# A change to a kernel

A Trainium2 kernel in raw Bass. Each change is traced through the code before it is run; then its result is given, and at the end why.

## The inputs

From the reference program:

~~~python
D_MODEL = 1024
BATCH = 1
SEQ = 256
DEPTH = 1
GRID_W = 64
CTX_LEN = 256
EPS = 1e-6
DN_HEADS = 4
DN_DK = 128
DN_DV = 128
DN_KEY = DN_HEADS * DN_DK
DN_VAL = DN_HEADS * DN_DV
DN_CONV = 3
CHUNK = 64
SC_WIDTH = 512
SC_CONV = 3
FN_GROUPS = 4
FN_GROUP_DIM = 128
FN_WIDTH = FN_GROUPS * FN_GROUP_DIM
N_BRANCH = 3
D_FF = ((8 * D_MODEL // 3 + 255) // 256) * 256
IN_SIZES = (2 * DN_KEY + DN_VAL, DN_VAL, 4 * DN_HEADS, 3 * SC_WIDTH, FN_WIDTH)
N_IN = 2 * DN_KEY + DN_VAL + DN_VAL + 4 * DN_HEADS + 3 * SC_WIDTH + FN_WIDTH
DEPTH_2 = 2
HEAD_DIM = 64
ROPE_BASE = 10000.0
CHUNK_2 = 128
D_RET = D_MODEL // 2
D_MLSTM = D_MODEL // 2
H_RET = D_RET // HEAD_DIM
H_MLSTM = D_MLSTM // HEAD_DIM
CONV_W = 3
AB_IN = 4 * D_RET + 4 * D_MLSTM + 4 * H_MLSTM
AB_SPLITS = tuple(int(s) for s in np.cumsum([D_RET] * 4 + [D_MLSTM] * 4))
H_ATTN = D_MODEL // HEAD_DIM
H_KV = 4
GQA_G = H_ATTN // H_KV
WINDOW = 128
BLK = 128
ATTN_IN = D_MODEL + 2 * H_KV * HEAD_DIM
def setup_inputs(seed=0):
    out = dict(first_inputs(seed))
    for name, value in second_inputs(seed + 1).items():
        if name != "x":
            out[name + "_2"] = value
    return out
def setup_inputs(seed=0):
    import zlib
    import numpy as np
    out = dict(_drawn_inputs(seed))
    spreads = {}
    factors = {'ctx': 12.032,
     'c_ctx': 20.693,
     'norm1_g': 6.198,
     'dn_a_log': 2.978,
     'dn_onorm_g': 35.307,
     'b_gate': 8.0,
     'norm2_g': 8.0,
     'final_g': 2.683,
     'norm_w_2': 5.555,
     'ret_norm_w_2': 8.0,
     'mlstm_conv_b_2': 64.0,
     'mlstm_norm_w_2': 46.26,
     'attn_q_norm_w_2': 21.458,
     'attn_k_norm_w_2': 8.0,
     'attn_sink_2': 8.0}
    for name, (base, spread) in spreads.items():
        noise = np.random.default_rng([zlib.crc32(name.encode()), seed]).standard_normal(out[name].shape)
        drawn = base * np.exp(spread * noise) if base else spread * noise
        out[name] = jnp.asarray(drawn.astype(out[name].dtype))
    for name, factor in factors.items():
        out[name] = (out[name] * factor).astype(out[name].dtype)
    return out
~~~

## The kernel

This version passes the check below. Parts that the changes do not touch are left out, as marked.

~~~python
import numpy as np
import concourse.bass as bass
import concourse.mybir as mybir
F32 = mybir.dt.float32
F32R = mybir.dt.float32r
ALU = mybir.AluOpType
ACT = mybir.ActivationFunctionType
AX = mybir.AxisListType
P = 128
D = 1024
KD = D // P
L = 256
T = 2 * L
CH = 128
NC = T // CH
GRID = 64
FF = ((8 * D // 3 + 255) // 256) * 256
KF = FF // P
BANKS = 8
RAW = 3
SLOT = KD * 256
SPLIT = 3
GROUPS = ((0, 8), (8, 8), (16, 6))
MODS = 3 * 24
MODS_FIRST = 9
EPS = 1e-6
BIG = 1e30
LV = 7
SMALL = {}
_n = 0
for _name, _w in (("cvec", 32), ("bmod", 144), ("gain", 48), ("fing", 8), ("bgate", 24), ("dconv", 36),
                  ("sconv", 12), ("onorm", 1), ("alog", 1), ("dtb", 1), ("eps", 1), ("eps64", 1), ("lgp", 8), ("lgb", 16),
                  ("mconv", 24), ("mcb", 8), ("gateb", 1), ("gatef", 1), ("retn", 4), ("mn", 4), ("qnw", 1), ("knw", 1),
                  ("sink", 16), ("poscol", 2), ("pick", 2)):
    SMALL[_name] = (_n, _n + _w)
    _n += _w
NSMALL = _n
def _columns(parts):
    at, n = {}, 0
    for name, w in parts:
        at[name] = (n, n + w)
        n += w
    return at, n
CALL, NCALL = _columns((("ident", P), ("mean_d", P), ("ones", P), ("mean_128", P), ("mean_64", P), ("big_f", P),
                        ("big_b", P)))
# ... lines 46 to 49 left out
def sprinkled(nm, j):
    return {"1": (2, 4, 8, 10, 14, 18, 20), "2": (2,)}.get(nm, ()).count(j)
ALL_POOL = ("z", "scc", "sx", "sb", "fn", "mg", "mv", "mo")
def make_plan():
    tile, chunks, entries, entry_of, fences = {}, [], [], {}, []
    def add(*key):
        tile[key] = len(tile)
    def chunk(name, i):
        chunks.append({"name": name, "i": i, "last": None, "entries": []})
    def direct(keys):
        for key in keys:
            add(*key)
        chunks[-1]["last"] = len(tile) - 1
    def entry(words, keys):
        c = chunks[-1]
        off = sum(entries[e]["words"] for e in c["entries"])
        c["entries"].append(len(entries))
        for key in keys:
            entry_of[key] = len(entries)
        by = 1 if keys[0][0] in ALL_POOL else len(entries) % 2
        nth = sum(e["by"] == by for e in entries) + 1
        entries.append({"chunk": len(chunks) - 1, "off": off, "words": words, "by": by, "nth": nth})
    def split(name, i, keys, words=KD * P):
        chunk(name, i)
        for key in keys:
            add(*key)
            entry(words, [key])
            entries[-1]["last"] = len(tile) - 1
    def load(name, i, keys):
        chunk(name, i)
        for key in keys:
            entry(KD * P, [key])
    def use(keys):
        for key in keys:
            add(*key)
            entries[entry_of[key]]["last"] = len(tile) - 1
    def by_token(name, i, keys):
        chunk(name, i)
        for key in keys:
            add(*key)
        for _ in range(2):
            entry(KD // 2 * 256, keys)
            entries[-1]["last"] = len(tile) - 1
    def fence():
        fences.append(len(entries))
    mods = [0]
    def mod(count=1):
        for _ in range(count):
            n = mods[0]
            if n < MODS:
                chunk("mod", n)
                direct([("modrow", n)])
            if 0 < n <= MODS:
                add("modcol", n - 1)
            mods[0] += 1
    def norm(name):
        add("ss", name)
    def ffn(name, early=None):
        for g, (k0, nk) in enumerate(GROUPS):
            if g == 2 and early:
                norm(early)
            for j in range(k0, k0 + nk):
                if j == 0:
# ... lines 113 to 307 left out
    ffn("2")
    return tile, chunks, entries, entry_of, fences + [len(entries)]
def build(nc, dram, out):
    tile, chunks, entries, entry_of, fences = make_plan()
    base = -(-nc.sbuf_base // 128) * 128
    limit = (nc.sbuf_usable_end - base) // 4
    words = [0]
    def sb(name, shape, at=None, dt=F32):
        n = int(np.prod(shape[1:]))
        start = words[0] if at is None else at
        assert start + n <= limit, (name, start + n, limit)
        if at is None:
            words[0] += n
        return nc.alloc_sbuf_tensor_at(name, list(shape), dt, offset=base + 4 * start)
    raw = [sb(f"raw{i}", [P, SLOT]) for i in range(RAW)]
    wh = [sb(f"wh{i}", [P, KD * P], dt=F32R) for i in range(SPLIT)]
    wl = [sb(f"wl{i}", [P, KD * P], dt=F32R) for i in range(SPLIT)]
    small = sb("small", [P, NSMALL + (-NSMALL) % 8])
    call = sb("const_all", [P, NCALL])
    phase_at = words[0]
    c1 = sb("const_1", [P, NC1])
    words[0] = phase_at + max(NC1, NC2)
    modrow_at = words[0]
    modrow = sb("modrow", [P, 2, 256])
    mods = sb("mods", [P, 3, 48, 2])
    coef = sb("coef", [P, 6, KD, 2])
    tiny_at = words[0]
    tiny = sb("tiny", [P, 320])
    spare = words[0]
    words[0] += 512
    rstd = sb("rstd", [P, T])
    res_c = sb("res_c", [P, KD, L])
    res_l = sb("res_l", [P, KD, L])
# ... lines 341 to 344 left out
    def S(name):
        a, b = SMALL[name]
        return small[:, a:b]
    def CA(name):
        a, b = CALL[name]
        return call[:, a:b]
    def K1(name):
        a, b = C1[name]
        return c1[:, a:b]
    ident = CA("ident")
    sqh = sb("sqh", [P, KD, T], h_at)
# ... lines 356 to 375 left out
    DB = ("A", "Tm", "TT", "X", "Y", "vb", "kd")
    B = {name: sb("d_" + name, [P, 2, 4, CH], a2 + 1024 * i) for i, name in enumerate(DB)}
# ... lines 378 to 386 left out
    RM = sb("RM", [P, T], h_at - 4096 + 1024)
    GT = sb("GT", [P, NC, P], h_at - 4096 + 1536)
# ... lines 389 to 403 left out
    QD = sb("QD", [P, 2, 4, P], arena + 18432 + 1024)
# ... lines 405 to 426 left out
    CN = sb("CN", [P, 2, 4, 65], arena + 6144)
# ... lines 428 to 439 left out
    PTa = sb("PTa", [P, 2, 2, NC, P], arena + 17408)
    asq = sb("asq", [P, 2, T], arena + 19456)
    ars = sb("ars", [P, 2, T], arena + 20480)
    artmp = sb("artmp", [P, 2, L], arena + 21504)
    rq = sb("rq", [P, KD, 4], tiny_at + 64)
    tin4 = sb("tin4", [P, 3, 16], tiny_at)
    def K2(name):
        a, b = C2[name]
        return c2[:, a:b]
    ps = nc.alloc_psum_tensor("ps", [P, BANKS, 512], F32)
    psum_full = nc.alloc_semaphore("psum_full")
    bank_free = [nc.alloc_semaphore(f"bank_free{i}") for i in range(BANKS)]
    landed = [nc.alloc_semaphore(f"landed{i}") for i in range(RAW)]
    hi_ready = nc.alloc_semaphore("hi_ready")
    lo_ready = [nc.alloc_semaphore("lo_dve"), nc.alloc_semaphore("lo_pool")]
    act_own = nc.alloc_semaphore("act_own")
    dve_own = nc.alloc_semaphore("dve_own")
    pool_own = nc.alloc_semaphore("pool_own")
    named = {}
    def sem(name):
        if name not in named:
            named[name] = nc.alloc_semaphore(name)
        return named[name]
    def full(eng, *key):
        eng.wait_ge(psum_full, tile[key] + 1)
    def evacuated(eng, *key):
        eng.wait_ge(bank_free[tile[key] % BANKS], tile[key] // BANKS + 1)
    def bank(*key):
        return ps[:, tile[key] % BANKS, :]
    def free(ins, *key):
        ins.then_inc(bank_free[tile[key] % BANKS], 1)
    def chunk_landed(eng, n):
        eng.wait_ge(landed[n % RAW], 16 * (n // RAW + 1))
    def entry_split(eng, e):
        eng.wait_ge(lo_ready[entries[e]["by"]], entries[e]["nth"])
    def part(e):
        x = entries[e]
        return raw[x["chunk"] % RAW][:, x["off"]:x["off"] + x["words"]]
    def splitter(one):
        done = [0]
        def ahead(*key, depth=SPLIT):
            e = entry_of[key]
            stop = min(e + depth, min(f for f in fences if f > e))
            while done[0] < stop:
                one(done[0])
                done[0] += 1
        return ahead
    own = {"act": 0, "dve": 0, "pool": 0}
    def linker(eng, who, s):
        def link(ins):
            own[who] += 1
            ins.then_inc(s, 1)
            eng.wait_ge(s, own[who])
        return link
    def chunk_of(s):
        return (s, (1, 0, 3, 2)[s])
    def vbf(i):
        return B["vb"][:, i].rearrange("p a b -> p (a b)")
    def softplus_act(act, link, name, r, midway=None):
        act.wait_ge(sem(name + "_x"), 1)
        link(nc.scalar.activation(r[:, 1, :], r[:, 0, :], ACT.Abs))
        nc.scalar.activation(r[:, 1, :], r[:, 1, :], ACT.Exp, scale=-1.0).then_inc(sem(name + "_e"), 1)
        if midway:
            midway()
        act.wait_ge(sem(name + "_w"), 1)
        nc.scalar.activation(r[:, 3, :], r[:, 2, :], ACT.Ln).then_inc(sem(name + "_ln"), 1)
    def softplus_dve(dve, link, name, r, tmp):
        V = nc.vector
        dve.wait_ge(sem(name + "_e"), 1)
        V.tensor_scalar(r[:, 2, :], r[:, 1, :], 1.0, None, ALU.add).then_inc(sem(name + "_w"), 1)
        dve.wait_ge(sem(name + "_ln"), 1)
        link(V.tensor_scalar(r[:, 2, :], r[:, 2, :], 1.0, None, ALU.subtract))
        link(V.tensor_scalar(tmp, r[:, 2, :], 5e-8, None, ALU.max))
        link(V.reciprocal(tmp, tmp))
        link(V.tensor_tensor(r[:, 3, :], r[:, 3, :], tmp, ALU.mult))
        link(V.tensor_tensor(r[:, 3, :], r[:, 3, :], r[:, 1, :], ALU.mult))
        link(V.scalar_tensor_tensor(tmp, r[:, 2, :], 0.0, r[:, 1, :], ALU.is_equal, ALU.mult))
        link(V.tensor_tensor(r[:, 3, :], r[:, 3, :], tmp, ALU.add))
    def scan_dve(dve, src, dst, op, start, done):
        V = nc.vector
        for d in range(2):
            rr = slice(32 * d, 32 * d + 32)
            turn = 1 if d == 0 else -1
            for c in range(NC):
                tk = slice(CH * c, CH * c + CH)
                ins = V.tensor_tensor_scan(dst[rr, tk][:, ::turn], CA("ones")[rr, :], src[rr, tk][:, ::turn], start,
                                           ALU.mult, op)
        ins.then_inc(sem(done), 1)
        dve.wait_ge(sem(done), 1)
    HALF = (slice(0, 64), slice(64, P))
    block_cm = nc.Block()
    block = block_cm.__enter__()
    @block.sync
    def _(sp):
        sp.dma_start(small[:, 0:NSMALL], dram["small"]).then_inc(sem("small_in"), 16)
        sp.dma_start(call[:], dram["const_all"]).then_inc(sem("small_in"), 16)
        sp.dma_start(res_c[:], dram["ctx"]).then_inc(sem("x_in"), 16)
        sp.dma_start(res_l[:], dram["x"]).then_inc(sem("x_in"), 16)
        for n, ch in enumerate(chunks):
            if n >= RAW:
                old = chunks[n - RAW]
                if old["last"] is not None:
                    sp.wait_ge(psum_full, old["last"] + 1)
                for e in old["entries"]:
                    entry_split(sp, e)
            src = dram[ch["name"]][ch["i"]]
            sp.dma_start(raw[n % RAW][:, 0:src.shape[1]], src).then_inc(landed[n % RAW], 16)
            if n == MODS_FIRST + 4:
                sp.dma_start(c1[:], dram["const_1"]).then_inc(sem("c1_in"), 16)
            if (ch["name"], ch["i"]) == ("ffn_in0", 0):
                full(sp, "ydn", KD - 1)
                sp.dma_start(res_c[:], dram["ctx_2"]).then_inc(sem("ctx2_in"), 16)
                sp.dma_start(c2[:], dram["const_2"]).then_inc(sem("ctx2_in"), 16)
            if (ch["name"], ch["i"]) == ("w_at", 0):
                full(sp, "fo1", 3 * KD - 1)
                sp.dma_start(window[:], dram["window"]).then_inc(sem("window_in"), 16)
        evacuated(sp, "fo2", 3 * KD - 1)
        sp.dma_start(out, res_l[:]).then_inc(sem("stored"), 16)
        sp.wait_ge(sem("stored"), 16)
    @block.gpsimd
    def _(pool):
        link = linker(pool, "pool", pool_own)
        def lo(e):
            if entries[e]["by"]:
                pool.wait_ge(hi_ready, e + 1)
                nc.gpsimd.tensor_tensor(wl[e % SPLIT][:, 0:entries[e]["words"]], part(e),
                                        wh[e % SPLIT][:, 0:entries[e]["words"]].bitcast(F32),
                                        ALU.subtract).then_inc(lo_ready[1], 1)
# ... lines 568 to 601 left out
    def _(pe):
# ... lines 603 to 605 left out
        def begin(*key):
            t = tile[key]
            assert t == nexts[0], (key, t, nexts[0])
            nexts[0] += 1
            if t >= BANKS:
                pe.wait_ge(bank_free[t % BANKS], t // BANKS)
            return ps[:, t % BANKS, :]
        def close(ins):
            ins.then_inc(psum_full, 1)
        def slot(name, i):
            while chunks[chunk_no[0]]["last"] is None:
                chunk_no[0] += 1
            n = chunk_no[0]
            assert (chunks[n]["name"], chunks[n]["i"]) == (name, i), (chunks[n], name, i)
            chunk_no[0] += 1
            chunk_landed(pe, n)
            return raw[n % RAW]
        def dense(key, xh, xl, nk, cols, before=None):
            e = entry_of[key]
            entry_split(pe, e)
            b = begin(*key)
            for k in range(nk):
                if before:
                    before(k)
                w = slice(P * k, P * k + P)
                nc.tensor.matmul(b[:, cols], wh[e % SPLIT][:, w], xh(k), start=(k == 0), stop=False)
                nc.tensor.matmul(b[:, cols], wh[e % SPLIT][:, w], xl(k), start=False, stop=False)
                ins = nc.tensor.matmul(b[:, cols], wl[e % SPLIT][:, w], xh(k), start=False, stop=(k == nk - 1))
            close(ins)
# ... lines 635 to 650 left out
        def plain(key, w, rhs, nk, cols):
            b = begin(*key)
            for k in range(nk):
                ins = nc.tensor.matmul(b[:, 0:cols], w(k), rhs(k), start=(k == 0), stop=(k == nk - 1))
            close(ins)
        ALL, LAT = slice(0, T), slice(L, T)
        def hdense(key, cols, first=None):
            out_cols = ALL if cols == ALL else slice(0, L)
            dense(key, lambda k: h_hi[:, k, cols], lambda k: h_lo[:, k, cols], KD, out_cols,
                  (lambda k: pe.wait_ge(sem(first + "_h"), k + 1)) if first else None)
        modn = [0]
        def mod_one():
            n = modn[0]
            modn[0] += 1
            if n == 0:
                pe.wait_ge(sem("cst_ready"), 1)
            if n < MODS:
                w = slot("mod", n)
                b = begin("modrow", n)
                for k in range(KD):
                    j = k % 4
                    o = SMALL["cvec"][0] + 16 * min(n // 24, 1) + 2 * k
                    ins = nc.tensor.matmul(b[32 * j:32 * j + 32, 0:256], small[:, o:o + 32],
                                           w[:, 256 * k:256 * k + 256], start=(k < 4), stop=(k >= 4),
                                           skip_group_check=True)
                close(ins)
            if 0 < n <= MODS:
                evacuated(pe, "modrow", n - 1)
                b = begin("modcol", n - 1)
                for i in range(2):
                    ins = nc.tensor.matmul(b[:, 2 * i:2 * i + 2], modrow[:, (n - 1) % 2, P * i:P * i + P], S("pick"),
                                           start=True, stop=True)
                close(ins)
        def mod(count=1):
            for _ in range(count):
                mod_one()
        def square_sum(name, k, cols, src=sqh):
            t = tile["ss", name]
            if k == 0:
                pe.wait_ge(bank_free[t % BANKS], t // BANKS)
            pe.wait_ge(sem(name + "_sq"), k + 1)
            ins = nc.tensor.matmul(ps[:, t % BANKS, cols], CA("mean_d"), src[:, k, cols], start=(k == 0),
                                   stop=(k == KD - 1))
            if k == KD - 1:
                begin("ss", name)
                close(ins)
        def norm(name, cols):
            for k in range(KD):
                square_sum(name, k, cols)
        def behind(name, m, cols, src=sqh):
            if m >= 2:
                square_sum(name, m - 2, cols, src)
            if m == KD - 1:
                square_sum(name, m - 1, cols, src)
                square_sum(name, m, cols, src)
# ... lines 706 to 720 left out
        def hdense_pair(keys, name):
            dense_pair(keys, lambda k: h_hi[:, k, :], lambda k: h_lo[:, k, :], ALL, name)
# ... lines 723 to 938 left out
        def turn(what, src):
            for c in range(NC):
                b = begin(what, c)
                for i in range(4):
                    ins = nc.tensor.transpose(b[:, P * i:P * i + P], src[:, i, CH * c:CH * c + CH], ident)
                close(ins)
# ... lines 945 to 951 left out
        def scores(what, key, c):
            b = [begin(what, key, e) for e in range(2)]
            tk = slice(CH * c, CH * c + CH)
            for t in range(4):
                for e, h in enumerate(HALF):
                    ins = nc.tensor.matmul(b[e][:, P * t:P * t + P], lk[h, t, tk], lq[h, t, tk], start=True, stop=True)
                    if t == 3:
                        close(ins)
# ... lines 960 to 1083 left out
        def query_sums(i):
            pe.wait_ge(sem("q_sq"), i + 1)
            b = begin("aqss", i)
            for qt in range(2):
                ins = nc.tensor.matmul(b[:, 2 * qt:2 * qt + 2], asq[:, i % 2, P * qt:P * qt + P],
                                       CA("mean_64")[:, 0:P:64], start=True, stop=True)
            close(ins)
            evacuated(pe, "aq", i)
            close(nc.tensor.matmul(begin("aqsw", i)[:, 0:L], K2("swap"), aq[:, i, :], start=True, stop=True))
# ... lines 1093 to 1137 left out
    def _(act):
        link = linker(act, "act", act_own)
        A = nc.scalar.activation
        eps = S("eps")
        modn = [0]
        def hi(e):
            x = entries[e]
            if x["off"] == 0:
                chunk_landed(act, x["chunk"])
            if e >= SPLIT:
                act.wait_ge(psum_full, entries[e - SPLIT]["last"] + 1)
            A(wh[e % SPLIT][:, 0:x["words"]], part(e), ACT.Copy).then_inc(hi_ready, 1)
        ahead = splitter(hi)
        def mod(count=1):
            for _ in range(count):
                n = modn[0]
                modn[0] += 1
                if n < MODS:
                    full(act, "modrow", n)
                    free(A(modrow[:, n % 2, :], bank("modrow", n)[:, 0:256], ACT.Copy), "modrow", n)
        def square(name, k, nm_res, dst=sqh):
            for r, cc in nm_res:
                ins = A(dst[:, k, cc], r[:, k, :], ACT.Square)
            ins.then_inc(sem(name + "_sq"), 1)
        def root(name, cols):
            full(act, "ss", name)
            free(A(rstd[:, cols], bank("ss", name)[:, cols], ACT.Sqrt, bias=eps), "ss", name)
        def norm(name, cols, nm_res):
            for k in range(KD):
                square(name, k, nm_res)
            root(name, cols)
        def behind(name, m, of, nm_res, dst=sqh):
            for k in ((m - 2,) if m < KD - 1 else (m - 2, m - 1, m)):
                if k >= 0:
                    evacuated(act, *of(k))
                    square(name, k, nm_res, dst)
        def shift(name, nidx, nm_res):
            lay, sec = nidx // 2, 3 * (nidx % 2)
            for k in range(KD):
                act.wait_ge(sem(name + "_mul"), k + 1)
                for r, cc in nm_res:
                    v = 0 if r is res_l else 1
                    ins = A(h_hi[:, k, cc], hraw[:, k % 4, cc], ACT.Identity,
                            bias=mods[:, lay, 8 * sec + k, v:v + 1])
                ins.then_inc(sem(name + "_hi"), 1)
        def decay(d, n):
            if d + n == 0:
                act.wait_ge(sem("ctx2_in"), 32)
            if n < 8:
                A((Wd if d == 0 else Wb)[:, 4 * (n % 2) + n // 2, :], K2("dist_f" if d == 0 else "dist_b"), ACT.Exp,
                  scale=S("lgb")[:, 8 * d + n:8 * d + n + 1])
            else:
                A(QD[:, d, n - 8, :], K2("pos_f" if d == 0 else "pos_b"), ACT.Exp,
                  scale=S("lgp")[:, 2 * (n - 8) + d:2 * (n - 8) + d + 1])
        CT, LT = (res_c, slice(0, L)), (res_l, slice(L, T))
        def final_squares(k):
            A(sqh[:, k, L:T], res_l[:, k, :], ACT.Square)
            A(sqh[:, k, 0:L], res_l[:, k, :], ACT.Square, scale=S("fing")[:, k:k + 1]).then_inc(sem("b1_sq"), 1)
        def ffn(nm, halves, early=None, after=None):
            c0 = T - L * halves
            for g, (k0, nk) in enumerate(GROUPS):
# ... lines 1199 to 1202 left out
                for j in range(k0, k0 + nk + 1):
                    if j < k0 + nk:
                        ahead("fa" + nm, j)
                        full(act, "fa" + nm, j)
                        if j >= 4:
                            act.wait_ge(sem("g_split" + nm), j - 3)
                        free(A(sil[:, j % 4, c0:T], bank("fa" + nm, j)[:, c0:T], ACT.Silu), "fa" + nm, j)
                        ahead("fb" + nm, j)
                        mod(sprinkled(nm, j))
                    if j > k0:
                        i = j - 1
                        evacuated(act, "fb" + nm, i)
                        A(gh[:, i - k0, c0:T], sil[:, i % 4, c0:T], ACT.Copy).then_inc(sem("g_hi" + nm), 1)
                for m in range(KD):
                    ahead("fo" + nm, KD * g + m, depth=min(SPLIT, KD * (3 - g) + 2 - m))
                    if nm == "0" and g < 2 and m < 6:
                        decay(g, 2 * m)
                        decay(g, 2 * m + 1)
                    if g == 2 and after == "c1":
                        behind(after, m, lambda k: ("fo" + nm, 2 * KD + k), (CT, LT))
                    if g == 2 and after == "b1":
                        for k in ((m - 2,) if m < KD - 1 else (m - 2, m - 1, m)):
                            if k >= 0:
                                evacuated(act, "fo0", 2 * KD + k)
                                final_squares(k)
        act.wait_ge(sem("small_in"), 32)
        A(S("cvec"), S("cvec"), ACT.Silu).then_inc(sem("cst_ready"), 1)
        act.wait_ge(sem("x_in"), 32)
        norm("a1", slice(0, T), (CT, LT))
        for _ in range(MODS_FIRST):
            mod()
        ahead("qkv", 0, depth=2)
        shift("a1", 0, (CT, LT))
        act.wait_ge(sem("cb_zero"), 1)
        for m in range(13):
            if m < 12:
# ... lines 1239 to 1241 left out
                full(act, "qkv", m)
                A(cb[:, m % 3, 1:1 + L], bank("qkv", m)[:, 0:L], ACT.Copy)
                free(A(cb[:, m % 3, L + 2:L + 2 + 4 * (GRID + 1)].rearrange("p (r w) -> p r w", r=4)[:, :, 0:GRID],
                       bank("qkv", m)[:, L:T].rearrange("p (r w) -> p r w", r=4), ACT.Copy), "qkv", m)
            if m >= 1:
                i = m - 1
                dst = qk[:, i, :] if i < 8 else vT[:, i - 8, :]
                act.wait_ge(sem("conv_sum"), i + 1)
                A(dst[:, 0:L], cy[:, i % 2, 0:L], ACT.Silu)
                A(dst[:, L:T].rearrange("p (r w) -> p r w", r=4),
                  cy[:, i % 2, L + 1:L + 1 + 4 * (GRID + 1)].rearrange("p (r w) -> p r w", r=4)[:, :, 0:GRID],
                  ACT.Silu).then_inc(sem("conv_done"), 1)
            if m < 12 and m % 2:
                mod()
        ahead("ba", 0)
        full(act, "ba", 0)
        A(rows[0:64, 0, :], bank("ba", 0)[0:64, :], ACT.Identity, bias=S("dtb")[0:64, :]).then_inc(sem("dsp_x"), 1)
        A(RM[64:P, :], bank("ba", 0)[64:P, :], ACT.Sigmoid)
        ahead("z", 0)
# ... lines 1261 to 1319 left out
        def open_gate(m):
            full(act, "g0", m)
            free(A(ogate[:, m, :], bank("g0", m)[:, 0:L], ACT.Sigmoid, bias=S("bgate")[:, m:m + 1]), "g0", m)
# ... lines 1323 to 1382 left out
        for k in range(KD):
            evacuated(act, "ydn", k)
            A(mgh[:, k, :], merged[:, k, :], ACT.Copy).then_inc(sem("mg_hi"), 1)
        mod(2)
        for m in range(KD):
# ... lines 1388 to 1408 left out
        def values(what):
            for half in range(2):
                for c in range(NC):
                    ahead(what, half, c)
                    full(act, what, half, c)
                    free(A(vext[:, c, 2 * half:2 * half + 2, :, 0:64],
                           bank(what, half, c)[:, 0:256].rearrange("p (t i e) -> p t i e", i=2, e=64), ACT.Copy),
                         what, half, c)
# ... lines 1417 to 1427 left out
        def head_norm(x, sq, ssname, rdy, steps=range(5)):
            for i in steps:
                if i < 4:
                    if i >= 2:
                        act.wait_ge(sem(rdy), i - 1)
                    A(msq[:, i % 2, :], x[:, i, :], ACT.Square).then_inc(sem(sq), 1)
                if i >= 1:
                    full(act, ssname, i - 1)
                    free(A(msq[:, (i - 1) % 2, :], bank(ssname, i - 1), ACT.Sqrt, bias=eps), ssname, i - 1)
        def conv_rows(m):
            what, i = (("mq", m), ("mk", m - 4))[m // 4]
            if m >= 3:
                act.wait_ge(sem("mconv_sum"), m - 2)
            ahead(what, i)
            full(act, what, i)
            free(A(cb2[:, m % 3, 1:1 + 2 * (L + 1)].rearrange("p (r w) -> p r w", r=2)[:, :, 0:L],
                   bank(what, i).rearrange("p (r w) -> p r w", r=2), ACT.Copy), what, i)
        def conv_silu(m):
            dst = lq[:, m, :] if m < 4 else lk[:, m - 4, :]
            act.wait_ge(sem("mconv_sum"), m + 1)
            A(dst.rearrange("p (r w) -> p r w", r=2),
              cy2[:, m % 2, 0:2 * (L + 1)].rearrange("p (r w) -> p r w", r=2)[:, :, 0:L], ACT.Silu,
              bias=S("mcb")[:, m:m + 1]).then_inc(sem("mconv_done"), 1)
        for m in range(9):
            if m == 4:
# ... lines 1453 to 1469 left out
        evacuated(act, "mg", 0)
        A(scr[0:64, 0, :], scr[0:64, 1, :], ACT.Identity, bias=S("gatef")[0:64, :]).then_inc(sem("mlf_x"), 1)
        softplus_act(act, link, "mlf", scr[0:64, 0:4, :])
        values("mv")
# ... lines 1474 to 1508 left out
        for k in range(KD):
            if k >= 4:
                act.wait_ge(sem("mout_ready"), k - 3)
            A(rmh[:, k, :], (rout if k < 4 else mout)[:, k % 4, :], ACT.Copy).then_inc(sem("rm_hi"), 1)
        for m in range(KD):
            ahead("abo", m, depth=min(SPLIT, KD + 2 - m))
# ... lines 1515 to 1535 left out
        def query_root(i):
            full(act, "aqss", i)
            free(A(rq[:, i, :], bank("aqss", i)[:, 0:4], ACT.Sqrt, bias=S("eps64"), scale=64.0), "aqss", i)
# ... lines 1539 to 1549 left out
        for u in range(16 + 2):
# ... lines 1551 to 1567 left out
            if u >= 2:
                full(act, "ao", u - 2)
                A(aoh[:, (u - 2) // 2, P * (u % 2):P * (u % 2) + P], bank("ao", u - 2)[:, 0:P],
                  ACT.Copy).then_inc(sem("ao_hi"), 1)
        for m in range(KD):
            ahead("ato", m, depth=min(SPLIT, KD + 2 - m))
# ... lines 1574 to 1579 left out
    def _(dve):
        link = linker(dve, "dve", dve_own)
        V = nc.vector
        modn = [0]
        def lo(e):
            if entries[e]["by"] == 0:
                dve.wait_ge(hi_ready, e + 1)
                V.tensor_tensor(wl[e % SPLIT][:, 0:entries[e]["words"]], part(e),
                                wh[e % SPLIT][:, 0:entries[e]["words"]].bitcast(F32),
                                ALU.subtract).then_inc(lo_ready[0], 1)
        ahead = splitter(lo)
        def mod(count=1):
            for _ in range(count):
                n = modn[0]
                modn[0] += 1
                if 0 < n <= MODS:
                    n -= 1
                    full(dve, "modcol", n)
                    lay, c = n // 24, n % 24
                    o = 48 * lay + 2 * c
                    bias = S("bmod")[:, o:o + 2].unsqueeze(2).to_broadcast([P, 2, 2])
                    free(V.tensor_tensor(mods[:, lay, 2 * c:2 * c + 2, :],
                                         bank("modcol", n)[:, 0:4].rearrange("p (m v) -> p m v", m=2), bias,
                                         ALU.add), "modcol", n)
                    if c in (7, 19):
                        evacuated(dve, "modcol", n)
                        i = 2 * lay + (c == 19)
                        sec = 1 if c == 7 else 4
                        g = S("gain")[:, 8 * i:8 * i + 8].unsqueeze(2).to_broadcast([P, KD, 2])
                        link(V.scalar_tensor_tensor(coef[:, i], mods[:, lay, 8 * sec:8 * sec + 8, :], 1.0, g,
                                                    ALU.add, ALU.mult))
        def inverse(name, cols):
            evacuated(dve, "ss", name)
            link(V.reciprocal(rstd[:, cols], rstd[:, cols]))
        def norm(name, idx, halves):
            lay, sec = idx // 2, 3 * (idx % 2)
            for k in range(KD + 1):
                if k < KD:
                    if k >= 4:
                        dve.wait_ge(sem(name + "_h"), k - 3)
                    for r, cc in halves:
                        v = 0 if r is res_l else 1
                        by = cfin[:, k:k + 1] if (name, v) == ("b1", 0) else coef[:, idx, k, v:v + 1]
                        ins = V.scalar_tensor_tensor(hraw[:, k % 4, cc], r[:, k, :], by, rstd[:, cc],
                                                     ALU.mult, ALU.mult)
                    ins.then_inc(sem(name + "_mul"), 1)
                if k > 0:
                    i = k - 1
                    dve.wait_ge(sem(name + "_hi"), i + 1)
                    for r, cc in halves:
                        v = 0 if r is res_l else 1
                        ins = V.scalar_tensor_tensor(h_lo[:, i, cc], hraw[:, i % 4, cc],
                                                     mods[:, lay, 8 * sec + i, v:v + 1],
                                                     h_hi[:, i, cc].bitcast(F32), ALU.add, ALU.subtract)
                    ins.then_inc(sem(name + "_h"), 1)
        CT, LT = (res_c, slice(0, L)), (res_l, slice(L, T))
        def ffn(nm, lay, halves, early=None):
            c0 = T - L * len(halves)
            for g, (k0, nk) in enumerate(GROUPS):
# ... lines 1639 to 1674 left out
        def conv(dst, src, w, n):
            link(V.tensor_scalar(dst[:, 0:n], src[:, 0:n], w[:, 0:1], None, ALU.mult))
            link(V.scalar_tensor_tensor(dst[:, 0:n], src[:, 1:n + 1], w[:, 1:2], dst[:, 0:n], ALU.mult, ALU.add))
            return V.scalar_tensor_tensor(dst[:, 0:n], src[:, 2:n + 2], w[:, 2:3], dst[:, 0:n], ALU.mult, ALU.add)
        for m in range(12):
            ahead("qkv", m)
            evacuated(dve, "qkv", m)
            if m >= 2:
                dve.wait_ge(sem("conv_done"), m - 1)
            conv(cy[:, m % 2, :], cb[:, m % 3, :], S("dconv")[:, 3 * m:3 * m + 3], 516).then_inc(sem("conv_sum"), 1)
            if m % 2:
                mod()
# ... lines 1687 to 1695 left out
        def l2norm(m):
            evacuated(dve, "l2", m)
            link(V.reciprocal(l2r[:, m % 2, :], l2r[:, m % 2, :]))
            V.scalar_tensor_tensor(qk[:, m, :], qk[:, m, :], P ** -0.5 if m < 4 else 1.0, l2r[:, m % 2, :],
                                   ALU.mult, ALU.mult).then_inc(sem("qk_ready"), 1)
# ... lines 1701 to 1728 left out
            free(V.tensor_tensor(scy[:, i, :], bank("sb", i)[:, 0:L], scy[:, i, :], ALU.mult), "sb", i)
# ... lines 1730 to 1740 left out
        def gates(gate):
            for m in range(KD):
                ahead(gate, m)
# ... lines 1744 to 1778 left out
                    ins = V.scalar_tensor_tensor(B["A"][:, d, i], bank("KK", n)[:, P * i:P * i + P], be,
                                                 B["E"][:, d, i], ALU.mult, ALU.mult)
# ... lines 1781 to 1895 left out
        link(V.tensor_tensor(cfin, coef[:, 2, :, 0], S("fing"), ALU.mult))
# ... lines 1897 to 1904 left out
        def rope(x, swapped, tmp):
            V.tensor_tensor(tmp, swapped, K2("rope_s"), ALU.mult)
            link(V.tensor_tensor(x, x, K2("rope_c"), ALU.mult))
            return V.tensor_tensor(x, x, tmp, ALU.add)
# ... lines 1909 to 1911 left out
            V.scalar_tensor_tensor(res_l[:, k, :], res_l[:, k, :], S("fing")[:, k:k + 1], rfin[:],
                                   ALU.mult, ALU.mult).then_inc(sem("x2_ready"), 1)
# ... lines 1914 to 1935 left out
        for s in range(NC):
# ... lines 1937 to 1971 left out
            if s < 3:
# ... lines 1973 to 1978 left out
                free(ins, "RU", s)
        def head_gain(x, ssname, gain, rdy, tiles=range(4)):
            for i in tiles:
                evacuated(dve, ssname, i)
                link(V.reciprocal(msq[:, i % 2, :], msq[:, i % 2, :]))
                link(V.scalar_tensor_tensor(x[:, i, :], x[:, i, :], gain[:, i:i + 1], msq[:, i % 2, :],
                                            ALU.mult, ALU.mult))
                V.tensor_tensor(x[:, i, :], x[:, i, :], gb[:, i, :], ALU.mult).then_inc(sem(rdy), 1)
# ... lines 1987 to 2091 left out
        for k in range(KD):
# ... lines 2093 to 2095 left out
            V.tensor_tensor(rml[:, k, :], (rout if k < 4 else mout)[:, k % 4, :], rmh[:, k, :].bitcast(F32),
                            ALU.subtract).then_inc(sem("rm_split"), 1)
        def project(what, lay, halves):
            for m in range(KD):
                ahead(what, m, depth=min(SPLIT, KD + 2 - m))
                full(dve, what, m)
                for r, cc in halves:
                    v = 0 if r is res_l else 1
                    src = bank(what, m)[:, cc] if len(halves) == 2 else bank(what, m)[:, 0:L]
                    ins = V.scalar_tensor_tensor(r[:, m, :], src, mods[:, lay, 16 + m, v:v + 1], r[:, m, :],
                                                 ALU.mult, ALU.add)
                free(ins, what, m)
# ... lines 2108 to 2115 left out
        def rotate(x, sw, z):
            t = artmp[:, z % 2, :]
            full(dve, *sw)
            link(V.tensor_tensor(t, bank(*sw)[:, 0:L], K2("rope_s"), ALU.mult))
            free(V.tensor_tensor(x, x, K2("rope_c"), ALU.mult), *sw)
            evacuated(dve, *sw)
            return V.tensor_tensor(x, x, t, ALU.add)
# ... lines 2123 to 2153 left out
                link(V.tensor_tensor(t4[:, 0:2], t4[:, 0:2], S("sink")[:, 2 * i:2 * i + 2], ALU.max))
# ... lines 2155 to 2176 left out
def _feat(a):
    return a.reshape(-1, P).T
def _chunks(w, cols=512):
    k, n = w.shape
    return np.ascontiguousarray(w.reshape(k // P, P, n // cols, cols).transpose(2, 1, 0, 3)).reshape(
        n // cols, P, k // P * cols)
def _tiles(w):
    k, n = w.shape
    return np.ascontiguousarray(w.reshape(k // P, P, n // 256, 2, P).transpose(2, 1, 3, 0, 4)).reshape(
        n // 256, P, 2 * k)
def _tokens(x):
    return np.ascontiguousarray(x.T.reshape(KD, P, -1).transpose(1, 0, 2))
def _constants():
# ... lines 2190 to 2194 left out
    def put(arr, table, name, value):
        a, b = table[name]
        arr[:, a:b] = value
# ... lines 2198 to 2240 left out
    for d in range(2):
        for t in range(4):
            for e in range(2):
                pair[32 * d + 2 * t + e, d, t, 64 * e:64 * e + 64] = 1.0
    put(c2, C2, "pair", pair.reshape(P, 8 * P))
    halves = np.zeros((P, 2, P))
    halves[:, 0, 0:64] = 1.0
    halves[:, 1, 64:] = 1.0
    put(c2, C2, "halves", halves.reshape(P, 2 * P))
    put(c2, C2, "block", half[:, None] == half[None, :])
    return [x.astype(np.float32) for x in (ca, c1, c2, win.reshape(P, 4 * L))]
def layout(a):
    f = np.float32
    sm = np.zeros((P, NSMALL), f)
    def put(name, value, rows=slice(None)):
        x, y = SMALL[name]
        sm[rows, x:y] = value
    cv = np.zeros((P, 2, KD, 2), f)
    cv[:, 0, :, 0] = _feat(a["c"][0])
    cv[:, 0, :, 1] = _feat(a["c_ctx"])
    cv[:, 1, :, 0] = _feat(a["c_2"][0])
    cv[:, 1, :, 1] = _feat(a["c_ctx_2"])
    put("cvec", cv.reshape(P, 32))
    put("bmod", np.concatenate([_feat(a["b_mod"][0]), _feat(a["ada_b_2"][0]), _feat(a["ada_b_2"][1])], 1))
    put("gain", np.concatenate([_feat(x) for x in (a["norm1_g"][0], a["norm2_g"][0], a["norm_w_2"][0, 0],
                                                   a["norm_w_2"][0, 1], a["norm_w_2"][1, 0], a["norm_w_2"][1, 1])], 1))
    put("fing", _feat(a["final_g"]))
    put("bgate", _feat(a["b_gate"][0]))
    put("dconv", a["dn_conv_w"][0].reshape(3, 12, P).transpose(2, 1, 0).reshape(P, 36))
    put("sconv", a["sc_conv_w"][0].reshape(3, 4, P).transpose(2, 1, 0).reshape(P, 12))
    put("onorm", a["dn_onorm_g"][0][:, None])
    for d in range(2):
# ... lines 2273 to 2275 left out
    put("eps64", 64 * EPS)
    put("lgp", a["ret_log_gamma_2"][0].reshape(2, 4, 2, 1).repeat(64, 3).transpose(2, 3, 1, 0).reshape(P, 8))
    put("lgb", np.broadcast_to(a["ret_log_gamma_2"][0].reshape(1, 16), (P, 16)))
    put("mconv", a["mlstm_conv_w_2"][0].reshape(3, 8, P).transpose(2, 1, 0).reshape(P, 24))
    put("mcb", _feat(a["mlstm_conv_b_2"][0]))
    gate_b = a["mlstm_gate_b_2"][0]
    for d in range(2):
        put("gateb", gate_b[2 * d][:, None], slice(32 * d, 32 * d + 8))
        put("gatef", gate_b[2 * d + 1][:, None], slice(32 * d, 32 * d + 8))
    put("retn", _feat(a["ret_norm_w_2"][0]))
    put("mn", _feat(a["mlstm_norm_w_2"][0]))
    put("qnw", np.concatenate([a["attn_q_norm_w_2"][0]] * 2)[:, None])
    put("knw", np.concatenate([a["attn_k_norm_w_2"][0]] * 2)[:, None])
    heads = [8 * (i // 4) + 4 * e + i % 4 for i in range(8) for e in range(2)]
    put("sink", np.broadcast_to(a["attn_sink_2"][0][heads], (P, 16)))
    pick = np.zeros((P, 2), f)
    for j in range(4):
        for v in range(2):
            pick[32 * j + v, v] = 1.0
    put("pick", pick)
    put("poscol", np.stack([P - 1.0 - np.arange(P), np.arange(P) * 1.0], 1))
    ca, c1, c2, window = _constants()
    ab = a["ab_w_in_2"][0]
    mg = np.zeros((D, P), f)
    for z, at in enumerate((0, 64, 32, 96)):
        mg[:, at:at + 8] = ab[:, 4096 + 8 * z:4104 + 8 * z]
    at = a["attn_w_in_2"][0]
    q_cols = at[:, 0:D].reshape(D, 16, 64)[:, heads].reshape(D, D)
    o_rows = a["attn_w_out_2"][0].reshape(16, 64, D)[heads].reshape(D, D)
    w_in = a["w_in"][0]
    ba = np.zeros((D, P), f)
    ba[:, 64:72] = w_in[:, 2048:2056]
    ba[:, 0:4] = w_in[:, 2056:2060]
    ba[:, 32:36] = w_in[:, 2060:2064]
    o = 2064
    w_in_cols = np.concatenate([w_in[:, 0:2048], w_in[:, o + 512:o + 1024], w_in[:, o + 1024:o + 1536],
                                w_in[:, o:o + 512], w_in[:, o + 1536:o + 2048]], 1)
    wg = a["w_gate"][0]
    order = [wg[:, D:2 * D], wg[:, 2 * D:3 * D], wg[:, 0:D]]
    def ffn_in(w):
        return _tiles(w.reshape(D, 2, KF, P).transpose(0, 2, 1, 3).reshape(D, 2 * FF))
# ... lines 2317 to 2337 left out
def kernel(**inputs):
# ... lines 2339 to 2342 left out
    for name, a in layout({k: np.asarray(v) for k, v in inputs.items()}).items():
        a = np.ascontiguousarray(a)
        arrays["in_" + name] = a
        dram[name] = nc.dram_tensor("in_" + name, a.shape, mybir.dt.from_np(a.dtype), kind="ExternalInput").ap()
    out = nc.dram_tensor("out_y", [P, KD, L], F32, kind="ExternalOutput").ap()
# ... lines 2348 to 2352 left out
~~~

## The check

Each version is built for the chip and then run in the instruction-level simulator with its race detector on. The run must end, and the outputs must be finite and agree with the reference within bounds. A version can fail by a data race, a semaphore race, a deadlock, NaN or inf, wrong values, a read of memory that it has not written, or a refusal by the build. The simulator fills memory that was never written with NaN and refuses most reads of bytes that still belong to an earlier tile. The race detector takes semaphore waits and drains, with what follows from them, as order. Queue order serves between TensorE's matmuls and transposes, except in the row-tile case below; on another engine it does not order a compute instruction's write after an earlier compute instruction's read, whatever the distance. It also counts as data races, when nothing orders them, two engines on one PSUM bank and 32-partition quadrant, reads included; two matmuls from different row tiles of one tiling mode into one bank and quadrant; and two Pool instructions in which different Q7 cores both read or both write the same 16 partitions, the cores being counted from each operand's start partition. A wait on an engine's compute instruction covers its earlier compute instructions. Most reads of SBUF or PSUM bytes last written under another tensor's name are refused, padding included.

## Change 1, to the kernel above

~~~diff
--- before.py
+++ after.py
@@ -16,7 +16,9 @@
 GRID = 64
 FF = ((8 * D // 3 + 255) // 256) * 256
 KF = FF // P
-BANKS = 8
+BANKS = 7
+SET = 4
+STRIP = 4 * SET - 2
 RAW = 3
 SLOT = KD * 256
 SPLIT = 3
@@ -28,10 +30,10 @@
 LV = 7
 SMALL = {}
 _n = 0
-for _name, _w in (("cvec", 32), ("bmod", 144), ("gain", 48), ("fing", 8), ("bgate", 24), ("dconv", 36),
+for _name, _w in (("cvec", 16 * STRIP + 32), ("bmod", 144), ("gain", 48), ("fing", 8), ("bgate", 24), ("dconv", 36),
                   ("sconv", 12), ("onorm", 1), ("alog", 1), ("dtb", 1), ("eps", 1), ("eps64", 1), ("lgp", 8), ("lgb", 16),
                   ("mconv", 24), ("mcb", 8), ("gateb", 1), ("gatef", 1), ("retn", 4), ("mn", 4), ("qnw", 1), ("knw", 1),
-                  ("sink", 16), ("poscol", 2), ("pick", 2)):
+                  ("sink", 16), ("poscol", 2), ("pick", 2 * SET)):
     SMALL[_name] = (_n, _n + _w)
     _n += _w
 NSMALL = _n
@@ -98,9 +100,9 @@
             n = mods[0]
             if n < MODS:
                 chunk("mod", n)
-                direct([("modrow", n)])
-            if 0 < n <= MODS:
-                add("modcol", n - 1)
+                chunks[-1]["last"] = -1
+            if n > 0 and n % SET == 0:
+                add("modcol", n // SET - 1)
             mods[0] += 1
     def norm(name):
         add("ss", name)
@@ -328,7 +330,7 @@
     c1 = sb("const_1", [P, NC1])
     words[0] = phase_at + max(NC1, NC2)
     modrow_at = words[0]
-    modrow = sb("modrow", [P, 2, 256])
+    modrow = sb("modrow", [P, 256])
     mods = sb("mods", [P, 3, 48, 2])
     coef = sb("coef", [P, 6, KD, 2])
     tiny_at = words[0]
@@ -446,7 +448,9 @@
     def K2(name):
         a, b = C2[name]
         return c2[:, a:b]
-    ps = nc.alloc_psum_tensor("ps", [P, BANKS, 512], F32)
+    ps = nc.alloc_psum_tensor("ps", [P, BANKS + 1, 512], F32)
+    def modsum():
+        return ps[:, BANKS, 0:256]
     psum_full = nc.alloc_semaphore("psum_full")
     bank_free = [nc.alloc_semaphore(f"bank_free{i}") for i in range(BANKS)]
     landed = [nc.alloc_semaphore(f"landed{i}") for i in range(RAW)]
@@ -538,7 +542,9 @@
         for n, ch in enumerate(chunks):
             if n >= RAW:
                 old = chunks[n - RAW]
-                if old["last"] is not None:
+                if old["name"] == "mod":
+                    sp.wait_ge(sem("mod_read"), old["i"] + 1)
+                elif old["last"] is not None:
                     sp.wait_ge(psum_full, old["last"] + 1)
                 for e in old["entries"]:
                     entry_split(sp, e)
@@ -666,20 +672,24 @@
                 pe.wait_ge(sem("cst_ready"), 1)
             if n < MODS:
                 w = slot("mod", n)
-                b = begin("modrow", n)
+                g, j = n // SET, n % SET
+                if j == 0 and g > 0:
+                    pe.wait_ge(sem("mod_rows"), g)
+                b = modsum()
                 for k in range(KD):
-                    j = k % 4
-                    o = SMALL["cvec"][0] + 16 * min(n // 24, 1) + 2 * k
-                    ins = nc.tensor.matmul(b[32 * j:32 * j + 32, 0:256], small[:, o:o + 32],
-                                           w[:, 256 * k:256 * k + 256], start=(k < 4), stop=(k >= 4),
-                                           skip_group_check=True)
-                close(ins)
-            if 0 < n <= MODS:
-                evacuated(pe, "modrow", n - 1)
-                b = begin("modcol", n - 1)
+                    i = k % 4
+                    o = SMALL["cvec"][0] + STRIP * (8 * min(n // 24, 1) + k) + 2 * (SET - 1 - j)
+                    ins = nc.tensor.matmul(b[32 * i:32 * i + 32, :], small[:, o:o + 32],
+                                           w[:, 256 * k:256 * k + 256], start=(j == 0 and k < 4),
+                                           stop=(j == SET - 1 and k >= 4), skip_group_check=True)
+                ins.then_inc(sem("mod_read"), 1)
+            if n > 0 and n % SET == 0:
+                g = n // SET - 1
+                pe.wait_ge(sem("mod_rows"), g + 1)
+                b = begin("modcol", g)
                 for i in range(2):
-                    ins = nc.tensor.matmul(b[:, 2 * i:2 * i + 2], modrow[:, (n - 1) % 2, P * i:P * i + P], S("pick"),
-                                           start=True, stop=True)
+                    ins = nc.tensor.matmul(b[:, 2 * SET * i:2 * SET * i + 2 * SET], modrow[:, P * i:P * i + P],
+                                           S("pick"), start=True, stop=True)
                 close(ins)
         def mod(count=1):
             for _ in range(count):
@@ -1152,9 +1162,12 @@
             for _ in range(count):
                 n = modn[0]
                 modn[0] += 1
-                if n < MODS:
-                    full(act, "modrow", n)
-                    free(A(modrow[:, n % 2, :], bank("modrow", n)[:, 0:256], ACT.Copy), "modrow", n)
+                if n < MODS and n % SET == SET - 1:
+                    g = n // SET
+                    act.wait_ge(sem("mod_read"), n + 1)
+                    if g > 0:
+                        full(act, "modcol", g - 1)
+                    A(modrow[:], modsum(), ACT.Copy).then_inc(sem("mod_rows"), 1)
         def square(name, k, nm_res, dst=sqh):
             for r, cc in nm_res:
                 ins = A(dst[:, k, cc], r[:, k, :], ACT.Square)
@@ -1226,7 +1239,8 @@
                                 evacuated(act, "fo0", 2 * KD + k)
                                 final_squares(k)
         act.wait_ge(sem("small_in"), 32)
-        A(S("cvec"), S("cvec"), ACT.Silu).then_inc(sem("cst_ready"), 1)
+        cols = S("cvec")[:, 0:16 * STRIP].rearrange("p (k w) -> p k w", k=16)[:, :, 2 * (SET - 1):2 * SET]
+        A(cols, cols, ACT.Silu).then_inc(sem("cst_ready"), 1)
         act.wait_ge(sem("x_in"), 32)
         norm("a1", slice(0, T), (CT, LT))
         for _ in range(MODS_FIRST):
@@ -1592,17 +1606,20 @@
             for _ in range(count):
                 n = modn[0]
                 modn[0] += 1
-                if 0 < n <= MODS:
-                    n -= 1
+                if n > 0 and n % SET == 0:
+                    n = n // SET - 1
                     full(dve, "modcol", n)
-                    lay, c = n // 24, n % 24
+                    lay, c = SET * n // 24, SET * n % 24
                     o = 48 * lay + 2 * c
-                    bias = S("bmod")[:, o:o + 2].unsqueeze(2).to_broadcast([P, 2, 2])
-                    free(V.tensor_tensor(mods[:, lay, 2 * c:2 * c + 2, :],
-                                         bank("modcol", n)[:, 0:4].rearrange("p (m v) -> p m v", m=2), bias,
-                                         ALU.add), "modcol", n)
-                    if c in (7, 19):
+                    for m in range(2):
+                        bias = S("bmod")[:, o + m:o + m + 2 * SET - 1:2].unsqueeze(2).to_broadcast([P, SET, 2])
+                        ins = V.tensor_tensor(mods[:, lay, 2 * c + m:2 * c + m + 2 * SET - 1:2, :],
+                                              bank("modcol", n)[:, 2 * SET * m:2 * SET * m + 2 * SET].rearrange(
+                                                  "p (j v) -> p j v", v=2), bias, ALU.add)
+                    free(ins, "modcol", n)
+                    if c + SET - 1 in (7, 19):
                         evacuated(dve, "modcol", n)
+                        c += SET - 1
                         i = 2 * lay + (c == 19)
                         sec = 1 if c == 7 else 4
                         g = S("gain")[:, 8 * i:8 * i + 8].unsqueeze(2).to_broadcast([P, KD, 2])
@@ -2260,7 +2277,9 @@
     cv[:, 0, :, 1] = _feat(a["c_ctx"])
     cv[:, 1, :, 0] = _feat(a["c_2"][0])
     cv[:, 1, :, 1] = _feat(a["c_ctx_2"])
-    put("cvec", cv.reshape(P, 32))
+    strips = np.zeros((P, 16, STRIP), f)
+    strips[:, :, 2 * (SET - 1):2 * SET] = cv.reshape(P, 16, 2)
+    put("cvec", np.concatenate([strips.reshape(P, 16 * STRIP), np.zeros((P, 32), f)], 1))
     put("bmod", np.concatenate([_feat(a["b_mod"][0]), _feat(a["ada_b_2"][0]), _feat(a["ada_b_2"][1])], 1))
     put("gain", np.concatenate([_feat(x) for x in (a["norm1_g"][0], a["norm2_g"][0], a["norm_w_2"][0, 0],
                                                    a["norm_w_2"][0, 1], a["norm_w_2"][1, 0], a["norm_w_2"][1, 1])], 1))
@@ -2288,9 +2307,9 @@
     put("knw", np.concatenate([a["attn_k_norm_w_2"][0]] * 2)[:, None])
     heads = [8 * (i // 4) + 4 * e + i % 4 for i in range(8) for e in range(2)]
     put("sink", np.broadcast_to(a["attn_sink_2"][0][heads], (P, 16)))
-    pick = np.zeros((P, 2), f)
+    pick = np.zeros((P, 2 * SET), f)
     for j in range(4):
-        for v in range(2):
+        for v in range(2 * SET):
             pick[32 * j + v, v] = 1.0
     put("pick", pick)
     put("poscol", np.stack([P - 1.0 - np.arange(P), np.arange(P) * 1.0], 1))
~~~

### Trace

1. Hunks in order:
- Constants: `BANKS` goes 8 to 7; `SET = 4` and `STRIP = 14` are added.
- `SMALL`: cvec goes 32 to 256 columns, pick 2 to 8.
- Plan: the modrow tiles vanish, a mod chunk gets `last = -1`, and modcol is added once per 4 chunks.
- `modrow` shrinks from [P,2,256] to [P,256].
- `ps` keeps 8 banks in total; bank 7 becomes `modsum()`.
- SP: raw slots of mod chunks are released by `mod_read`.
- PE: four chunks accumulate into bank 7, then one pair of modcol matmuls.
- ACT: one copy per set, which increments `mod_rows`; the Silu runs on a strided view.
- DVE: two strided adds per set, with coef on the set's last chunk.
- Layout: cvec strips and the wider pick.

2. Do the strips put each chunk's rows in the right place? `o = cvec + 14*(8*min(n//24,1)+k) + 2*(3-j)`, and the window is 32 wide. The data of block kk sits at 14*kk+6 and +7, so within the window it is at 2j and 2j+1. The next block's data appears at 14+2j and 15+2j, and the one after at 28+2j. The previous block's lies at 2j-8, which is -2 for j=3 and so outside. Rows 0 to 7 therefore receive only the chunk's own pair, and zeros from the other three chunks. Rows 14 and up collect junk, but `pick[32*j+v, v]` with v below 8 ignores them. Largest window: kk=15, j=0 gives 216 to 248, within 256, and the tail is the 32 zero columns from `layout`. This closes.

3. Silu: `[:, 0:224].rearrange("p (k w) -> p k w", k=16)[:, :, 6:8]` is exactly the data columns. Block order kk = 8*layer + k matches `cv.reshape(P, 16, 2)`. ACT has waited `small_in` >= 32, and PE waits `cst_ready` before its first read of `small`. Zero columns come from the DMA, so nothing unwritten is read.

4. Accumulation in bank 7. `start=(j == 0 and k < 4)`: for j=0, k=0..3 each start quadrant k, and k=4..7 add to those quadrants. For j=1..3 every matmul adds. The Trainium skill's PSUM page says `first_mm` clears the bank only on the quadrants written, so quadrant starts do not disturb one another, and matmuls into other banks in between leave bank 7's bits alone. All 128 partitions and 256 columns are overwritten by the starts. Each matmul contracts all 128 rows, so no two row tiles arise.

5. Handshakes, g=0: PE runs n=0..3, each ending with `ins.then_inc(sem("mod_read"), 1)`. ACT at n=3 waits `mod_read` >= 4, copies bank 7 to modrow, and `mod_rows` becomes 1. PE at n=4 waits `mod_rows` >= 1 before `start` on bank 7, then waits >= 1 again for modcol 0. At n=7 ACT waits `mod_read` >= 8 and `full modcol 0` before overwriting the single modrow. That tile was issued at PE's n=4, before the n=7 matmuls, so no cycle arises here. Last trip: n=68..71 gives `mod_read` 72, ACT writes set 17 and `mod_rows` becomes 18; PE at n=72 skips the chunk and emits modcol 17. Both buffers are ordered in both directions, and only PE and ACT touch bank 7.

6. What if mod is called more than 73 times? The old `n <= MODS` bound is gone, so n=76 would make PE wait for `mod_rows` 19, which ACT never gives since its test keeps `n < MODS`. The printed calls are 9, 6 in the qkv loop, 2, 7 and 1; others are left out. No printed line shows a 77th call, so the question cannot become a finding.

7. Raw slots. SP waits `mod_read` >= old i + 1; chunk i's last matmul makes that count, and a wait on it covers PE's earlier ones. `slot` skips chunks with `last` None; -1 is not None, so mod chunks are still found. Entry lists of mod chunks are empty.

8. modcol matmul: lhsT `modrow[:, P*i:P*i+P]` is [128,128], rhs pick is [128,8], the output is columns 8i to 8i+7. Column 2j+v sums the four quadrant rows for chunk 4g+j, variant v. DVE reads `8m:8m+8` as (j v) and writes `mods[:, lay, 2c+m : 2c+m+7 : 2]`, four entries at 2(c+j)+m. For c=20, m=1 the end is 48, in bounds. The bias end is at most 96+40+1+7 = 144, the width of bmod. The values match the old mapping.

9. coef: `c + 3 in (7, 19)` holds for c=4 and c=16; `evacuated(dve, "modcol", n)` uses the set index before c changes, and the free on the second add covers the first. Section 1 is mods 8..15, chunks 4..7; section 4 is 32..39, chunks 16..19. Each is written by exactly this set.

10. Are mods now late for a reader? A section is 4 chunks, one set. Its last chunk 4s+3 was formerly finished in call n=4s+4, and the set finishes in the same call. With `MODS_FIRST` = 9, calls n=0..8 give sets 0 and 1, so coef 0 and mods 0..15 exist before `shift("a1", ...)`. Readers on ACT wait `_mul` from DVE, which covers the adds.

11. Seven rotating banks. `bank_free`, `bank` and `begin` all use BANKS consistently. The sharp place is `square_sum`, which at k=0 waits for tile t-7 to be evacuated before `begin("ss")`. For a `behind` loop of eight tiles X0..X7 followed by ss, t = X0+8, so the bank is X1's. At m=2, X1 is already issued and its evacuation needs no later PE tile. X3..X7 fall on other banks, so the accumulation is undisturbed. One extra modcol tile in between would still leave t-7 at X2. Other spots holding several banks: `scores` opens two, `turn` uses them in order. The remaining phases are left out.

12. Space: small grows by 224 + 6 = 230 words before padding and modrow gives back 256, so the total does not grow. `modrow_at` survives; a tensor placed there with more than 256 words would reach `mods`, but no printed line places one. The deciding lines are left out.

13. Operand legality: ACT reads PSUM and writes SBUF fp32; each DVE add has one PSUM input; PE reads SBUF and writes one 256-column fp32 region inside one bank. Semaphores gain two names.

14. Weighing: no fault follows from the printed lines. The riskiest new access is the reuse of the single modrow, closed by `full(act, "modcol", g - 1)`, with bank 7 closed by the `mod_rows` wait at j == 0. The residual doubt is a left-out phase that needs eight banks or a wider overlay at `modrow_at`. The forecast is that the version passes.

Verdict before the run: it passes the check (chance of passing: 77 in 100).

### Result

The version passed the check. It also gave the right result on a Trainium2 chip.

## Why change 1 passed

A near version failed with a data race:

~~~text
PsumBankConflict: PSUM bank conflict (core 0): PE WRITE(ps) and the earlier Activation READ(ps) both use PSUM bank 7, partitions 0-31, and nothing orders them: the earlier instruction is Activation instruction #19 and engine PE is only synchronized with Activation instructions through #17.
Prior Instruction I-13853 : ACT Activation wait:S[mod_read]>=4 out=[dt.float32@modrow_61_set:[[256, 128], [1, 256]]] in=[dt.float32@ps_set+3584:[[4096, 128], [1, 256]], 0, 1, 0] func=ActivationFunctionType.Copy  update:S[mod_rows]++1
[cut]
~~~

From that version to this one:

~~~diff
--- before.py
+++ after.py
@@ -450,6 +450,6 @@
         return c2[:, a:b]
     ps = nc.alloc_psum_tensor("ps", [P, BANKS + 1, 512], F32)
-    def modsum(g):
-        return ps[:, BANKS, 256 * (g % 2):256 * (g % 2) + 256]
+    def modsum():
+        return ps[:, BANKS, 0:256]
     psum_full = nc.alloc_semaphore("psum_full")
     bank_free = [nc.alloc_semaphore(f"bank_free{i}") for i in range(BANKS)]
@@ -674,7 +674,7 @@
                 w = slot("mod", n)
                 g, j = n // SET, n % SET
-                if j == 0 and g >= 2:
-                    pe.wait_ge(sem("mod_rows"), g - 1)
-                b = modsum(g)
+                if j == 0 and g > 0:
+                    pe.wait_ge(sem("mod_rows"), g)
+                b = modsum()
                 for k in range(KD):
                     i = k % 4
@@ -1168,5 +1168,5 @@
                     if g > 0:
                         full(act, "modcol", g - 1)
-                    A(modrow[:], modsum(g), ACT.Copy).then_inc(sem("mod_rows"), 1)
+                    A(modrow[:], modsum(), ACT.Copy).then_inc(sem("mod_rows"), 1)
         def square(name, k, nm_res, dst=sqh):
             for r, cc in nm_res:
~~~

The riskiest place is the start of each new set. PE writes bank 7 again while ACT may still be copying the previous set's sums out of it. The closing lines are `if j == 0 and g > 0:` and `pe.wait_ge(sem("mod_rows"), g)`. At n=4 PE needs `mod_rows` >= 1, which only ACT's copy of set 0 raises, so that read has finished before the first `start` matmul. The last such wait asks for 17 at n=68.

The near version gave alternate sets alternate halves of the bank and waited only from `g >= 2`, for `g - 1`. At n=4 there was no wait, so PE wrote columns 256 to 511 while ACT could be reading columns 0 to 255. The message names this: the ACT copy with `wait:S[mod_read]>=4`, out of order with a PE write in bank 7, partitions 0-31. PE was synchronized only through ACT #17, and the copy is #19. Its own `mod_rows` wait for modcol 0 comes after n=4's matmuls.

The deciding rule is in the check's text and the Trainium skill's PSUM page: two engines on one bank and 32-partition quadrant conflict, disjoint columns included. The page reports that as a measured chip error, so the near version would likely be harmed there (not run). With one half, a wait for `g` orders every set.

The trace in hindsight. The forecast was right. Step 5 decided it, by tracing the `mod_rows` wait before the first matmul of a set at n=4.

Step 2 is false in one number: "the previous block's lies at 2j-8, which is -2 for j=3". Block kk-1 has data at 14*kk-8 and the window starts at 14*kk+6-2j, so it lies at 2j-14, which is -8 for j=3. It is outside either way.

The pass settles the doubts left in steps 6, 11 and 12 for this program: no call made PE wait for a set that never comes, no left-out phase deadlocked on seven banks, and no overlay at `modrow_at` reached a fault. Those three rested on left-out lines.

To carry over. When PSUM partial sums move into one bank held outside the rotation, check that the next set's first write waits for the evacuating engine's read of the previous set; using the other half of the same bank does not remove the need for that wait.
